# A change to a kernel

A Trainium2 kernel in raw Bass for eight cores. Each change is traced through the code before it is run; then its result is given, and at the end why.

## The inputs

From the reference program:

~~~python
D_MODEL = 1024
BATCH = 16
SEQ = 2048
DEPTH = 1
RET_HEADS = 4
RET_DK = 256
RET_DV = 512
RET_QK_W = RET_HEADS * RET_DK
RET_V_W = RET_HEADS * RET_DV
RET_CHUNK = 128
ROPE_BASE = 10000.0
POOL_WINDOWS = (2, 4, 8, 16)
POOL_GROUPS = 4
POOL_GROUP_W = 256
POOL_W = POOL_GROUPS * POOL_GROUP_W
IN_SIZES = (RET_QK_W, RET_QK_W, RET_V_W, RET_V_W, POOL_W, D_MODEL, D_MODEL)
IN_W = sum(IN_SIZES)
D_FF = 2816
N_MOD = 9
EPS = 1e-6
def setup_inputs(seed: int = 0) -> dict:
    key = jax.random.key(seed)
    ks = jax.random.split(key, 20)
    f = jnp.float32
    def nrm(k, shape, s):
        return jax.random.normal(k, shape, f) * s
    L, D = DEPTH, D_MODEL
    return {
        "x": nrm(ks[0], (BATCH, SEQ, D), 1.0),
        "c": nrm(ks[1], (BATCH, D), 1.0),
        "ada_w": nrm(ks[2], (L, D, N_MOD * D), 0.5 * D ** -0.5),
        "ada_b": nrm(ks[3], (L, N_MOD * D), 0.01),
        "norm_ffn1": 1.0 + nrm(ks[4], (L, D), 0.02),
        "ffn1_w13": nrm(ks[5], (L, D, 2 * D_FF), D ** -0.5),
        "ffn1_w2": nrm(ks[6], (L, D_FF, D), D_FF ** -0.5),
        "norm_mix": 1.0 + nrm(ks[7], (L, D), 0.02),
        "w_in": nrm(ks[8], (L, D, IN_W), D ** -0.5),
        "ret_gn_w": 1.0 + nrm(ks[9], (L, RET_V_W), 0.02),
        "w_ret_branch": nrm(ks[10], (L, RET_V_W, D), RET_V_W ** -0.5),
        "pool_lin": nrm(ks[11], (L, POOL_GROUPS, POOL_GROUP_W, POOL_GROUP_W), POOL_GROUP_W ** -0.5),
        "pool_scale": 1.0 + nrm(ks[12], (L, POOL_W), 0.1),
        "w_pool_branch": nrm(ks[13], (L, POOL_W, D), POOL_W ** -0.5),
        "w_out": nrm(ks[14], (L, D, D), D ** -0.5),
        "norm_ffn2": 1.0 + nrm(ks[15], (L, D), 0.02),
        "ffn2_w13": nrm(ks[16], (L, D, 2 * D_FF), D ** -0.5),
        "ffn2_w2": nrm(ks[17], (L, D_FF, D), D_FF ** -0.5),
        "norm_final": 1.0 + nrm(ks[18], (D,), 0.02),
    }
~~~

## The kernel

This version passes the check below. Parts that the changes do not touch are left out, as marked.

~~~python
import numpy as np
from contextlib import ExitStack
import concourse.bass as bass
import concourse.mybir as mybir
from concourse.bass_utils import run_bass_kernel_spmd
F32 = mybir.dt.float32
BF16 = mybir.dt.bfloat16
U8 = mybir.dt.uint8
AF = mybir.ActivationFunctionType
ALU = mybir.AluOpType
NCORES = 8
D = 1024
SEQ = 2048
BPC = 2
T = 512
NT = SEQ // T
NTILES = BPC * NT
# ... lines 18 to 24 left out
def _consts():
    half = 128
    inv = (1.0 / (10000.0 ** (np.arange(half, dtype=np.float32) / half))).astype(np.float32)
    pos = np.arange(SEQ, dtype=np.float32)
    ang = (pos[None, :] * inv[:, None]).astype(np.float32)
    cosT = np.cos(ang.astype(np.float64)).astype(np.float32)
    sinT = np.sin(ang.astype(np.float64)).astype(np.float32)
    cs = np.stack([cosT.reshape(128, NT, T), sinT.reshape(128, NT, T)], axis=0).transpose(2, 1, 0, 3)
    lg = np.log1p(-(2.0 ** (-5.0 - np.arange(4, dtype=np.float64))))
    idx = np.arange(128, dtype=np.float64)
    ident = np.eye(128, dtype=np.float32)
    mask = np.zeros((128, 4, 128), np.float64)
    for h in range(4):
        mask[:, h, :] = np.where(idx[None, :] >= idx[:, None], np.exp(-lg[h] * (idx[:, None] + 1.0)), 0.0) / 16.0
    kdec = np.zeros((128, 4), np.float64)
    epst = np.zeros((128, 4), np.float64)
    for h in range(4):
        kdec[:, h] = np.exp(lg[h] * (127.0 - idx)) / 16.0
        epst[:, h] = EPS * np.exp(-2.0 * lg[h] * (idx + 1.0))
    rcfix = np.zeros((128, 4, 16), np.float64)
    for g, w in enumerate(WINDOWS):
        rcfix[:, g, :] = (1.0 / np.minimum(np.arange(16) + 1.0, float(w)))[None, :]
    cst = np.concatenate([ident, mask.reshape(128, 512), kdec, epst, rcfix.reshape(128, 64)], axis=1).astype(np.float32)
    cdec = [float(np.exp(lg[h] * 128.0)) for h in range(4)]
    return np.ascontiguousarray(cs), cst, cdec
C_ID, C_MASK, C_KDEC, C_EPS, C_RC, C_END = 0, 128, 640, 644, 648, 712
V_GN, V_PS, V_FIN = 104, 120, 96
class Fill:
    def __init__(self, seq, bank, use):
        self.seq, self.bank, self.use = seq, bank, use
        self.full = seq + 1
        self.free = use + 1
# ... lines 57 to 70 left out
        self.uses[bank] += 1
        assert key not in self.named, key
        self.named[key] = f
        return f
    def __getitem__(self, key):
        return self.named[key if isinstance(key, tuple) else (key,)]
def build_program():
    cs_np, cst_np, cdec = _consts()
    nc = bass.Bass("TRN2", target_bir_lowering=False)
    def din(name, shape, dt=F32):
        return nc.dram_tensor(name, list(shape), dt, kind="ExternalInput").ap()
    x_d = din("x", [NTILES, 128, 8, T])
# ... lines 83 to 88 stand in the diff
    wr_d = din("w_ret", [8, 128, 16, 128])
    pl_d = din("pool_lin_t", [128, 4, 2, 256])
    wp_d = din("w_pool", [4, 128, 2, 1024])
    wo_d = din("w_out", [2, 4, 128, 1024])
    cs_d = din("cossin", [NT, 128, 2, T])
    cst_d = din("cst", [128, C_END])
    out_d = nc.dram_tensor("out", [NTILES, 128, 8, T], F32, kind="ExternalOutput").ap()
    def scr(name, shape):
        return nc.dram_tensor(name, list(shape), BF16, kind="Internal").ap()
    s13 = [scr("s13_0", [11, 128, 4096]), scr("s13_1", [11, 128, 4096])]
    s2 = [scr("s2_0", [8, 128, 2816]), scr("s2_1", [8, 128, 2816])]
    sin_s = scr("s_in", [18, 128, 4096])
# ... lines 101 to 108 left out
    def sb(off, shape, dt):
        n = int(np.prod(shape)) * (2 if dt == BF16 else 4)
        assert off + n <= TOT, (off, n)
        ap = arena[:, off:off + n].bitcast(dt)
        if len(shape) == 2:
            ap = ap.rearrange("p (a b) -> p a b", a=shape[0])
        elif len(shape) == 3:
            ap = ap.rearrange("p (a b c) -> p a b c", a=shape[0], b=shape[1])
        return ap
    def psf(f, c0=0, c1=512):
        return pst[f.bank][:, c0:c1]
    def psh(f, c0=0, c1=1024):
        return pst[f.bank][:, :].bitcast(BF16)[:, c0:c1]
    stF = sb(32768, (4, 2, 512), F32)
    stB = sb(49152, (4, 2, 512), BF16)
    hT = [sb(57344, (8, 512), BF16), sb(65536, (8, 512), BF16)]
    cosv = sb(73728, (512,), F32)
    sinv = sb(75776, (512,), F32)
    cossin = sb(73728, (2, 512), F32)
    cst = sb(77824, (C_END,), F32)
    M0 = 77824 + 4 * C_END
    identb = sb(M0, (128,), BF16)
    onesb = sb(M0 + 256, (128,), BF16)
    vecT = sb(M0 + 512, (128,), F32)
    modT = sb(M0 + 1088, (2, 72), F32)
    Asc = sb(M0 + 1664, (3, 2, 8), F32)
    Gsc = sb(M0 + 1856, (3, 2, 8), F32)
    Uh = sb(M0 + 2048, (8, 16), F32)
    st6 = sb(M0 + 2560, (4, 6), F32)
    mv = sb(M0 + 2656, (4, 2), F32)
    rs4 = sb(M0 + 2688, (4,), F32)
    nb4 = sb(M0 + 2704, (4,), F32)
# ... lines 141 to 146 stand in the diff
    def ring(i, shape):
        return sb(R0 + (i % NRING) * RING_B, shape, BF16)
    def ar(off, shape, dt):
        return sb(A0 + off, shape, dt)
    xT = [sb(0, (8, 512), F32), sb(16384, (8, 512), F32), sb(32768, (8, 512), F32), ar(16384, (8, 512), F32)]
    hid = ar(0, (NS, 512), BF16)
    sa = [ar(22528, (512,), F32), ar(24576, (512,), F32)]
    ofin = ar(26624, (8, 512), F32)
    slot44 = [1024 * i for i in range(16)] + [32768 + 1024 * i for i in range(16)] + [63488 + 1024 * i for i in range(12)]
    hid2 = [[ar(slot44[NS * j + i], (512,), BF16) for i in range(NS)] for j in range(2)]
    sa2 = [ar(75776, (512,), F32), ar(77824, (512,), F32)]
    cb = ar(79872, (2, D), F32)
# ... lines 159 to 164 stand in the diff
    wpf = sb(49152, (2, D), F32)
    wpb = ar(79872, (2, D), BF16)
    wfold = ar(83968, (2, D), BF16)
    sq = ar(49152, (8, 512), BF16)
    sqf = [ar(49152 + 2048 * i, (512,), F32) for i in range(3)]
    sqsum = ar(55296, (512,), F32)
    sqsumb = ar(49152, (512,), BF16)
    rsd = ar(57344, (512,), F32)
    tmpn = [ar(59392, (512,), F32), ar(61440, (512,), F32)]
    qT = ar(0, (8, 512), BF16)
    kT = ar(8192, (8, 512), BF16)
    v_tok = ar(16384, (4, 2048), BF16)
# ... lines 177 to 181 left out
    U = [ar(57344, (2, 528), F32), ar(61568, (2, 528), F32)]
    ptmp = [ar(65792, (2, 528), F32), ar(70016, (2, 528), F32)]
    sig_ar = ar(74240, (8, 512), BF16)
    pooledT = ar(8192, (8, 512), BF16)
    sig_ap = ar(49152, (8, 512), BF16)
    t2 = ar(16384, (8, 512), F32)
    t1 = [ar(0, (512,), F32), ar(2048, (512,), F32)]
    merged = ar(63488, (8, 512), BF16)
    def sem(name):
        return es.enter_context(nc.semaphore(name))
    full = sem("psum_full")
    free = [sem(f"bank_free{i}") for i in range(8)]
# ... lines 194 to 199 stand in the diff
    s_ms = sem("mod_section")
    s_wrl = sem("w_ret_loaded")
    s_wrs = sem("w_ret_scaled")
    s_wrst = [sem("w_ret_stored0"), sem("w_ret_stored1")]
    s_plT = sem("pool_lin_loaded")
    s_wpl = sem("w_pool_loaded")
    s_wps = sem("w_pool_scaled")
    s_wfst = sem("folded_w_pool_stored")
    s_w = [sem(f"ring{i}") for i in range(NRING)]
    s_conv = {}
    for name, n in (("w13_0", 11), ("w2_0", 8), ("in", 18), ("o", 2), ("w13_1", 11), ("w2_1", 8)):
        for blk in range(n):
# ... lines 212 to 241 left out
    ps = Banks()
# ... lines 243 to 278 left out
    nth_sum = {j: i for i, j in enumerate(j for j in job_list if j not in by_pe)}
# ... lines 280 to 298 left out
    slot_of = {key: i for i, (key, _, _) in enumerate(loads)}
# ... lines 300 to 302 left out
    def shift(n, b, dc):
        return modT[:, b, 3 * n * 8 + dc:3 * n * 8 + dc + 1]
    def ada_at(p, step):
        first = 16 if p == 0 else 24 * p
        if p == 0 and step % 4 == 0 and 8 <= step < 40:
            return first + step // 4 - 2
        if p in (1, 2) and step % 5 == 3 and step < 40:
            return first + step // 5
        if p in (1, 2) and step >= 44:
            return first + 8 + step - 44
        return None
    def wret_at(p, step):
        return step // 5 if p == 3 and step % 5 == 3 and step < 40 else None
# ... lines 316 to 322 stand in the diff
            at_load = 0
        elif ada_block[ada_before[j]] < 19:
            at_load = ada_block[ada_before[j]] + 2
# ... lines 326 to 332 stand in the diff
            f = ps.take(*key, bank=bank)
            if f.use:
                e.wait_ge(free[f.bank], f.use)
            return f
        def weights(t, name, blk):
            i = slot_of[t, name, blk]
            e.wait_ge(s_w[i % NRING], 16 * (i // NRING + 1))
            return ring(i, loads[i][2])
        def done_with(t, name, blk, f):
            used_up_to[slot_of[t, name, blk]] = f.full
        def evacuated(*key):
            f = ps[key]
            e.wait_ge(free[f.bank], f.free)
        def norm_sum(j):
            f = begin("norm", *j)
            if j in by_pe:
                for dc in range(8):
                    e.wait_ge(s_sq, 8 * job[j] + dc + 1)
                    i = e.matmul(psf(f), lhsT=onesb, rhs=sq[:, dc, :], start=dc == 0, stop=dc == 7)
            else:
                e.wait_ge(s_sum, 7 * nth_sum[j] + 7)
                i = e.matmul(psf(f), lhsT=onesb, rhs=sqsumb, start=True, stop=True)
            i.then_inc(full, 1)
        def up(t, l, blk, w, sl):
            s = 2 * blk + sl
            for half in range(2):
                f = begin("up", t, l, s, half)
                for dc in range(8):
                    if s == 0 and half == 0:
                        e.wait_ge(s_h, 8 * nth_norm[t, 2 * l] + dc + 1)
                    c0 = half * 256 + sl * 128
                    i = e.matmul(psf(f), lhsT=w[:, dc, c0:c0 + 128], rhs=hT[t % 2][:, dc, :], start=dc == 0, stop=dc == 7)
                i.then_inc(full, 1)
            return f
        def down(t, l, ds, w, hidden):
            f = begin("down", t, l, ds)
            for s in range(NS):
                if ds == 0:
                    evacuated("up", t, l, s, 1)
                i = e.matmul(psf(f), lhsT=w[:, s, :], rhs=hidden(s), start=s == 0, stop=s == NS - 1)
            i.then_inc(full, 1)
            return f
        def fold_pool(g):
# ... lines 376 to 378 left out
            for cc in range(2):
                for n in range(2):
                    f = begin("fold", g, cc, n)
                    for jj in range(2):
                        i = e.matmul(psf(f), lhsT=plT[:, g, jj, cc * 128:(cc + 1) * 128],
                                     rhs=wpb[:, jj, n * 512:(n + 1) * 512], start=jj == 0, stop=jj == 1)
                    i.then_inc(full, 1)
        def ffn_pair(p):
            late = late_norms("J", p)
            for n, (blk, j) in enumerate(up_order(p)):
# ... lines 389 to 420 left out
        def mixer(t):
            h = hT[t % 2]
            held = {}
            def project(name, i, blk0, bank=None):
# ... lines 425 to 427 left out
                f = begin(name, t, i, bank=bank)
                for dc in range(8):
                    if name == "q" and i == 0:
                        e.wait_ge(s_h, 8 * nth_norm[t, 1] + dc + 1)
                    m = e.matmul(psf(f), lhsT=held[name][:, dc, i % 4 * 128:(i % 4 + 1) * 128], rhs=h[:, dc, :],
# ... lines 433 to 436 left out
            def k_tokens(c, bank):
                if (4 * t + c) % 16 == 15:
                    return
                f = begin("kt", t, c, bank=bank)
# ... lines 441 to 445 left out
            def scores(c, bank):
                f = begin("score", t, c, bank=bank)
                cs = slice(c * 128, (c + 1) * 128)
                for hd in range(4):
                    for fi in range(2):
                        fc = 2 * hd + fi
                        m = e.matmul(psf(f, hd * 128, (hd + 1) * 128), lhsT=kT[:, fc, cs], rhs=qT[:, fc, cs],
                                     start=fi == 0, stop=fi == 1)
                m.then_inc(full, 1)
            def heads_out(c):
                k = 4 * t + c
                for hd in range(4):
                    f = begin("o", t, c, hd, bank=hd)
# ... lines 459 to 462 left out
                    m = e.matmul(psf(f), lhsT=S_sb[c % 2][:, hd * 128:(hd + 1) * 128],
                                 rhs=v_tok[:, c, hd * 512:(hd + 1) * 512], start=True, stop=k % 16 == 0)
                    for dc in range(2 if k % 16 else 0):
                        if dc == 0:
                            e.wait_ge(s_stb, copies(k - 1, hd))
                        m = e.matmul(psf(f), lhsT=qT[:, 2 * hd + dc, c * 128:(c + 1) * 128], rhs=stB[:, hd, dc, :],
                                     start=False, stop=dc == 1)
                    m.then_inc(full, 1)
            def state_add(c, hd):
# ... lines 472 to 475 left out
                for dc in range(2):
                    f = begin("st", t, c, hd, dc, bank="high")
                    e.matmul(psf(f), lhsT=kd[:, hd, dc * 128:(dc + 1) * 128],
                             rhs=v_tok[:, c, hd * 512:(hd + 1) * 512], start=True, stop=True).then_inc(full, 1)
            def heads_transposed(c, u, bank):
                f = begin("ot", t, c, u, bank=bank)
# ... lines 482 to 492 left out
            for nb in range(4):
                w = weights(t, "in", 4 + nb)
                for c in range(4):
                    f = begin("v", t, 4 * nb + c)
                    for dc in range(8):
                        m = e.matmul(psf(f), lhsT=h[:, dc, c * 128:(c + 1) * 128], rhs=w[:, dc, :],
# ... lines 499 to 533 left out
            for blk in range(4):
                w = weights(t, "r", blk)
                for dl in range(2):
                    f = begin("yr", t, 2 * blk + dl)
                    if blk == 0 and dl == 0:
                        evacuated("ot", t, 3, 1)
                    for ec in range(16):
                        m = e.matmul(psf(f), lhsT=w[:, dl, ec, :], rhs=sgT[:, ec, :], start=ec == 0, stop=ec == 15)
                    m.then_inc(full, 1)
                done_with(t, "r", blk, f)
            for blk in range(2):
                w = weights(t, "p", blk)
                for dl in range(4):
                    f = begin("yp", t, 4 * blk + dl)
                    for kc in range(8):
# ... lines 549 to 553 left out
                        m = e.matmul(psf(f), lhsT=w[:, kc, dl * 128:(dl + 1) * 128], rhs=pooledT[:, kc, :],
                                     start=kc == 0, stop=kc == 7)
                    m.then_inc(full, 1)
                done_with(t, "p", blk, f)
            for blk in range(2):
                w = weights(t, "o", blk)
                for dl in range(4):
                    f = begin("wo", t, 4 * blk + dl)
                    for kc in range(8):
                        if blk == 0 and dl == 0:
                            e.wait_ge(s_mg, 8 * t + kc + 1)
                        m = e.matmul(psf(f), lhsT=w[:, kc, dl * 128:(dl + 1) * 128], rhs=merged[:, kc, :],
# ... lines 566 to 572 stand in the diff
                ffn_pair(t)
            elif kind == "M":
                mixer(t)
            else:
                ffn(t)
        norm_sum((NTILES - 1, 3))
    @block.sync
    def _(e):
        at = 0
        def ring_load():
            nonlocal at
            (t, name, blk), src, shape = loads[at]
            if at >= NRING:
                e.wait_ge(full, used_up_to[at - NRING])
            if t == 0:
                if name == "r":
                    for i in range(2):
                        e.wait_ge(s_wrst[i], 16 * 4)
                elif name == "p":
                    e.wait_ge(s_wfst, 16 * 8)
                else:
                    e.wait_ge(s_conv[name, blk], 16)
            e.dma_start(out=ring(at, shape), in_=src).then_inc(s_w[at % NRING], 16)
# ... lines 596 to 608 stand in the diff
            e.dma_start(out=sr[i], in_=wrb[i % 2]).then_inc(s_wrst[i % 2], 16)
        def wp_load(g):
            if g:
                e.wait_ge(s_wps, 2 * g)
            else:
                e.wait_ge(s_wrs, 8)
            e.dma_start(out=wpf, in_=wp_d[g]).then_inc(s_wpl, 16)
        def fold_store(g):
            for cc in range(2):
                kc = 2 * g + cc
                for n in range(2):
                    f = ps["fold", g, cc, n]
                    e.wait_ge(free[f.bank], f.free)
                e.dma_start(out=sp_s[:, :, kc * 512:(kc + 1) * 512].rearrange("b p c -> p b c"),
                            in_=wfold[:, cc, :].rearrange("p (b c) -> p b c", b=2)).then_inc(s_wfst, 16)
        def x_load(j, half):
            t, n = j
            b = xbuf(j)
            if n == 2 and t >= 2:
                e.wait_ge(s_fo, 8 * nth_final[t - 2, 3] + 4 * half + 4)
            elif x_use(j) > 1:
                e.wait_ge(s_xs[b][half], 16 * (x_use(j) - 1))
            if n:
                e.wait_ge(s_xs[xbuf((t, n - 1))][half], 16 * x_use((t, n - 1)))
            src = xs_d if n else x_d
            e.dma_start(out=xT[b][:, 4 * half:4 * half + 4, :], in_=src[t][:, 4 * half:4 * half + 4, :]).then_inc(
                s_x[b][half], 16)
        def x_store(j, half):
            t, n = j
            b = xbuf(j)
            f = ps["wo", t, 4 * half + 3] if n else ps["down", t, 0, 4 * half + 3]
            e.wait_ge(free[f.bank], f.free)
            e.dma_start(out=xs_d[t][:, 4 * half:4 * half + 4, :], in_=xT[b][:, 4 * half:4 * half + 4, :]).then_inc(
                s_xs[b][half], 16)
        def beside(k, n):
# ... lines 644 to 650 left out
            if before and before[0] == "F":
# ... lines 652 to 654 left out
                if n in (10, 12):
                    for j in late_norms(kind, t):
                        x_load(j, (n - 10) // 2)
            elif kind == "M":
                first = 4 if t else 1
                if n in (first, first + 1):
                    for j in late_norms(kind, t):
                        x_load(j, n - first)
            elif n in (5, 6):
                for j in late_norms(kind, t):
                    x_load(j, n - 5)
            if kind == "J":
                for j in ada_loads.get(19 * t + n, []):
                    ada_load(j)
# ... lines 669 to 677 left out
                        fold_store(0)
            if kind == "M" and t == 0:
                if n == 1:
                    wp_load(3)
                if n in (0, 2, 4):
                    fold_store(1 + n // 2)
                if n == 3:
                    f = ps["fold", 3, 1, 1]
                    e.wait_ge(full, f.full)
                    e.dma_start(out=cossin, in_=cs_d[0]).then_inc(s_cs, 16)
        def store(t, dc):
            e.wait_ge(s_fo, 8 * nth_final[t, 3] + dc + 1)
# ... lines 690 to 702 stand in the diff
        for k, (kind, t) in enumerate(stages):
            if kind == "M" and t:
                e.wait_ge(s_rt, 8 * t)
                e.wait_ge(s_ro, 16 * t)
                e.dma_start(out=cossin, in_=cs_d[t % NT]).then_inc(s_cs, 16)
            for n in range(26 if kind == "M" else 19):
                if k or n >= 2:
                    ring_load()
                beside(k, n)
        for dc in range(8):
            store(NTILES - 1, dc)
        e.wait_ge(s_out, 16 * 8 * NTILES)
    @block.scalar
    def _(e):
        def square(j, dc):
# ... lines 718 to 722 left out
            e.activation(out=sq[:, dc, :] if j in by_pe else sqf[dc % 3], in_=xT[xbuf(j)][:, dc, :], func=AF.Square, bias=0.0,
                         scale=1.0).then_inc(s_sq, 1)
# ... lines 725 to 728 left out
        def root(j):
# ... lines 730 to 737 left out
            e.activation(out=rsd, in_=psf(f), func=AF.Sqrt, bias=EPS, scale=1.0).then_inc(free[f.bank], 1)
        def affine(j, dc):
            t, n = j
            e.wait_ge(s_xn, 8 * nth_norm[j] + dc + 1)
            if j == (0, 0):
                e.activation(out=hT[0][:, dc, :], in_=normed_at(j, dc), func=AF.Identity, scale=1.0,
                             bias=shift(0, 0, dc)).then_inc(s_h, 1)
                return
            e.activation(out=hT[t % 2][:, dc, :], in_=normed_at(j, dc), func=AF.Identity, scale=Asc[:, n, t // NT, dc:dc + 1],
                         bias=shift(n, t // NT, dc)).then_inc(s_h, 1)
        def silu(t, l, s, dst, last):
            f = ps["up", t, l, s, 0]
            e.wait_ge(full, f.full)
            if last:
                g = ps[last]
                e.wait_ge(free[g.bank], g.free)
            e.activation(out=dst, in_=psf(f), func=AF.Silu, bias=0.0, scale=1.0).then_inc(free[f.bank], 1)
        def folded(g):
# ... lines 756 to 759 left out
            for cc in range(2):
                for n in range(2):
                    f = ps["fold", g, cc, n]
                    e.wait_ge(full, f.full)
                    e.copy(out=wfold[:, cc, n * 512:(n + 1) * 512], in_=psf(f)).then_inc(free[f.bank], 1)
        def ffn_pair(p):
            late = late_norms("J", p)
            done = []
            for n, (blk, j) in enumerate(up_order(p)):
# ... lines 769 to 783 left out
            if late[0][1] == 1:
                e.wait_ge(s_mods, 3)
# ... lines 786 to 799 left out
        def ffn(t):
# ... lines 801 to 807 left out
            for ds in range(8):
# ... lines 809 to 813 left out
                e.wait_ge(free[f.bank], f.free)
# ... lines 815 to 817 left out
        def mixer(t):
# ... lines 819 to 821 left out
            if t == 0:
                for half in range(2):
                    e.wait_ge(s_xs[3][half], 16 * 2)
            for i in range(16):
# ... lines 826 to 828 left out
                e.copy(out=v_tok[:, c, nb * 512:(nb + 1) * 512], in_=psf(f)).then_inc(free[f.bank], 1)
                if i == 8:
                    root(late)
                if i >= 12:
                    if late == (0, 2) and i == 12:
                        e.wait_ge(s_mods, 5)
                    affine(late, 2 * i - 24)
                    affine(late, 2 * i - 23)
            def gate(i):
                f = ps["g", t, i]
                e.wait_ge(full, f.full)
                e.activation(out=sgT[:, i, :], in_=psf(f), func=AF.Silu, bias=0.0, scale=1.0).then_inc(free[f.bank], 1)
            def pool_in(i):
# ... lines 842 to 846 left out
                e.copy(out=U[g % 2][:, i % 2, 16:528], in_=psf(f)).then_inc(free[f.bank], 1)
            def sigmoid(name, dst, i):
                f = ps[name, t, i]
                e.wait_ge(full, f.full)
                e.activation(out=dst[:, i, :], in_=psf(f), func=AF.Sigmoid, bias=0.0, scale=1.0).then_inc(
                    free[f.bank], 1)
# ... lines 853 to 859 left out
            def head_norm(c, hd):
# ... lines 861 to 865 left out
                e.activation(out=on_t[c % 2][:, hd, :], in_=psf(f), func=AF.Identity, scale=rs4[:, hd:hd + 1],
                             bias=nb4[:, hd:hd + 1]).then_inc(free[f.bank], 1)
            for c in range(4):
                fill(c, 0)
                fill(c, 1)
                e.wait_ge(s_vq, 4 * t + c + 1)
                e.activation(out=sq4, in_=vq4, func=AF.Sqrt, bias=0.0, scale=1.0).then_inc(s_sq4, 1)
                fill(c, 2)
                head_norm(c, 0)
                head_norm(c, 1)
                fill(c, 3)
                head_norm(c, 2)
                head_norm(c, 3)
                for i in range(4, 8):
                    fill(c, i)
            for i in range(8):
# ... lines 882 to 887 stand in the diff
        e.wait_ge(s_mods, 1)
        for dc in range(8):
            affine((0, 0), dc)
        for dc in range(8):
            square_next((1, 0), dc)
        for kind, t in stages:
            if kind == "J":
                ffn_pair(t)
            elif kind == "M":
                mixer(t)
            else:
                ffn(t)
        root((NTILES - 1, 3))
    @block.vector
    def _(e):
        def add_square(j, dc):
# ... lines 904 to 909 left out
            e.tensor_tensor(out=sqsumb if dc == 7 else sqsum, in0=sqf[0] if dc == 1 else sqsum, in1=sqf[dc % 3],
                            op=ALU.add).then_inc(s_sum, 1)
        def recip(j):
            f = ps[("norm",) + j]
            e.wait_ge(free[f.bank], f.free)
            e.reciprocal(out=rsd, in_=rsd).then_inc(s_rsd, 1)
        def final(j, dc):
            if dc == 0:
                e.wait_ge(s_rsd, job[j] + 1)
                if nth_final[j]:
                    e.wait_ge(s_out, 16 * 8 * nth_final[j])
            e.scalar_tensor_tensor(out=ofin[:, dc, :], in0=xT[xbuf(j)][:, dc, :], scalar=vecT[:, V_FIN + dc:V_FIN + dc + 1],
                                   in1=rsd, op0=ALU.mult, op1=ALU.mult).then_inc(s_fo, 1)
        def ada(j):
# ... lines 924 to 930 stand in the diff
                                       op1=ALU.mult, accum_out=modR[:, b, j:j + 1]).then_inc(s_ad, 1)
# ... lines 932 to 938 stand in the diff
            e.wait_ge(s_ms, i + 1)
            if i % 3 == 1:
                e.scalar_tensor_tensor(out=Asc[:, n, :, :], in0=modT[:, :, 8 * i:8 * i + 8], scalar=1.0,
                                       in1=vecT[:, 72 + 8 * n:80 + 8 * n].unsqueeze(1).broadcast_to([128, 2, 8]),
                                       op0=ALU.add, op1=ALU.mult).then_inc(s_mods, 1)
            elif i % 3 == 2:
                e.tensor_scalar(out=Gsc[:, n, :, :], in0=modT[:, :, 8 * i:8 * i + 8],
                                scalar1=0.5 if n != 1 else 1.0, scalar2=None, op0=ALU.mult).then_inc(s_mods, 1)
        def scale_w_ret(i):
            e.wait_ge(s_wrl, 16 * (i + 1))
            if i >= 2:
                e.wait_ge(s_wrst[i % 2], 16 * (i // 2))
            e.tensor_tensor(out=wrb[i % 2], in0=wrf, in1=vecT[:, V_GN:V_GN + 16].unsqueeze(2).broadcast_to([128, 16, 128]),
                            op=ALU.mult).then_inc(s_wrs, 1)
        def scale_w_pool(g):
            e.wait_ge(s_wpl, 16 * (g + 1))
# ... lines 955 to 959 left out
            for jj in range(2):
                e.tensor_scalar(out=wpb[:, jj, :], in0=wpf[:, jj, :],
                                scalar1=vecT[:, V_PS + 2 * g + jj:V_PS + 2 * g + jj + 1],
                                scalar2=None, op0=ALU.mult).then_inc(s_wps, 1)
        def product(t, l, s, silu, dst):
            f, g = ps["up", t, l, s, 0], ps["up", t, l, s, 1]
            e.wait_ge(free[f.bank], f.free)
            e.wait_ge(full, g.full)
            e.tensor_tensor(out=dst, in0=silu, in1=psf(g), op=ALU.mult).then_inc(free[g.bank], 1)
        def residual(t, l, ds):
# ... lines 970 to 972 left out
            e.scalar_tensor_tensor(out=x[:, ds, :], in0=psf(f), scalar=Gsc[:, 2 * l, t // NT, ds:ds + 1], in1=x[:, ds, :],
                                   op0=ALU.mult, op1=ALU.add).then_inc(free[f.bank], 1)
        def ffn_pair(p):
# ... lines 976 to 983 left out
            for n, (blk, j) in enumerate(up_order(p)):
                for sl in range(2):
                    step, s = 2 * n + sl, 2 * blk + sl
                    product(2 * p + j, 0, s, sa2[step % 2], hid2[j][s])
                    if p == 0 and step == 1:
                        recip((1, 0))
                    if 20 <= step < 28:
                        add_square(late[0], step - 20)
                    if step == 34:
                        recip(late[0])
# ... lines 994 to 996 left out
            if p == 0:
                e.wait_ge(s_mods, 2)
            for q in range(16):
                residual(2 * p + q % 2, 0, q // 2)
                if q == 5 and len(late) > 1:
                    recip(late[1])
                between(44 + q)
        def ffn(t):
            early, late = early_norm("F", t), late_norms("F", t)
            for s in range(NS):
                product(t, 1, s, sa[s % 2], hid[:, s, :])
                if early and s == 3:
                    recip(early)
# ... lines 1010 to 1013 left out
            for ds in range(8):
                residual(t, 1, ds)
                if late and ds == 0:
                    recip(late[0])
# ... lines 1018 to 1021 left out
        def rope(t, name, j):
            for hd in range(4):
# ... lines 1024 to 1029 left out
                e.tensor_tensor(out=r[0], in0=psf(f1), in1=cosv, op=ALU.mult)
                e.tensor_tensor(out=r[1], in0=psf(f2), in1=sinv, op=ALU.mult).then_inc(s_rt, 1)
                e.tensor_tensor(out=r[2], in0=psf(f1), in1=sinv, op=ALU.mult).then_inc(free[f1.bank], 1)
                e.tensor_tensor(out=r[3], in0=psf(f2), in1=cosv, op=ALU.mult).then_inc(free[f2.bank], 1)
# ... lines 1034 to 1036 left out
        def mixer(t):
            b = t // NT
            x = xT[t % 2]
            def decayed_keys(c):
                if (4 * t + c) % 16 != 15:
                    f = ps["kt", t, c]
                    e.wait_ge(full, f.full)
                    e.tensor_tensor(out=kd, in0=psh(f).rearrange("p (a b) -> p a b", a=4),
                                    in1=cst[:, C_KDEC:C_KDEC + 4].unsqueeze(2).broadcast_to([128, 4, 256]),
                                    op=ALU.mult).then_inc(free[f.bank], 1)
                f = ps["score", t, c]
                e.wait_ge(full, f.full)
                e.tensor_tensor(out=S_sb[c % 2], in0=psf(f), in1=cst[:, C_MASK:C_MASK + 512], op=ALU.mult).then_inc(
                    free[f.bank], 1)
            def head_stats(c):
# ... lines 1052 to 1055 left out
                for hd in range(4):
                    f = ps["o", t, c, hd]
                    e.wait_ge(full, f.full)
                    e.bn_stats(out=st6[:, hd, :], in_=psf(f)).then_inc(s_bs, 1)
# ... lines 1060 to 1065 left out
                e.tensor_tensor(out=vq4, in0=mv[:, :, 1], in1=cst[:, C_EPS:C_EPS + 4], op=ALU.add).then_inc(s_vq, 1)
            def head_scales(c):
                k = 4 * t + c
                e.wait_ge(s_sq4, k + 1)
                if k:
                    f = ps["o", t, c - 1, 3] if c else ps["o", t - 1, 3, 3]
                    e.wait_ge(free[f.bank], f.free)
                e.reciprocal(out=rs4, in_=sq4).then_inc(s_rcp, 1)
                e.wait_ge(s_rcp, k + 1)
                e.scalar_tensor_tensor(out=nb4, in0=mv[:, :, 0], scalar=-1.0, in1=rs4, op0=ALU.mult,
                                       op1=ALU.mult).then_inc(s_rs4, 1)
            def state(c, hd):
# ... lines 1078 to 1080 left out
                for dc in range(2):
                    f = ps["st", t, c, hd, dc]
                    e.wait_ge(full, f.full)
                    if k % 16 == 0:
                        if k:
                            e.wait_ge(s_stb, copies(k - 2, hd))
                        else:
                            for half in range(2):
                                e.wait_ge(s_xs[2][half], 16 * 2)
                        e.tensor_copy(out=stF[:, hd, dc, :], in_=psf(f)).then_inc(free[f.bank], 1)
                        continue
                    e.wait_ge(s_stb, copies(k - 1, hd))
                    e.scalar_tensor_tensor(out=stF[:, hd, dc, :], in0=stF[:, hd, dc, :], scalar=cdec[hd], in1=psf(f),
                                           op0=ALU.mult, op1=ALU.add).then_inc(free[f.bank], 1)
            def state_copy(c, hd):
                if (4 * t + c) % 16 == 15:
                    return
                for dc in range(2):
                    f = ps["st", t, c, hd, dc]
                    e.wait_ge(free[f.bank], f.free)
                e.tensor_copy(out=stB[:, hd, :, :], in_=stF[:, hd, :, :]).then_inc(s_stb, 1)
            def gated(c, u):
                f = ps["ot", t, c, u]
                sg = sgT[:, 8 * u:8 * u + 8, c * 128:(c + 1) * 128]
                if c == 0:
                    g = ps["g", t, 8 * u + 7]
                    e.wait_ge(free[g.bank], g.free)
                e.wait_ge(full, f.full)
                e.tensor_tensor(out=sg, in0=psh(f).rearrange("p (a b) -> p a b", a=8), in1=sg, op=ALU.mult).then_inc(
                    free[f.bank], 1)
            def pooled(g):
                w = WINDOWS[g]
                e.wait_ge(s_pw, 4 * t + g + 1)
                e.scalar_tensor_tensor(out=pooledT[:, 2 * g:2 * g + 2, :], in0=ptmp[g % 2][:, :, 16:528], scalar=1.0 / w,
                                       in1=U[g % 2][:, :, 16:528], op0=ALU.mult, op1=ALU.subtract).then_inc(s_pd, 1)
# ... lines 1116 to 1118 left out
            recip(late_norms("M", t)[0])
# ... lines 1120 to 1144 left out
            for i in range(8):
# ... lines 1146 to 1148 left out
                e.wait_ge(free[g.bank], g.free)
                e.tensor_tensor(out=t2[:, i, :], in0=psf(f), in1=sig_ar[:, i, :], op=ALU.mult).then_inc(free[f.bank], 1)
            for i in range(8):
# ... lines 1152 to 1154 left out
                e.wait_ge(free[g.bank], g.free)
                if i >= 2:
                    e.wait_ge(s_mg, 8 * t + i - 1)
                if i == 0:
                    g = ps["yr", t, 7]
                    e.wait_ge(free[g.bank], g.free)
                e.tensor_tensor(out=t1[i % 2], in0=psf(f), in1=sig_ap[:, i, :], op=ALU.mult).then_inc(free[f.bank], 1)
                e.wait_ge(free[f.bank], f.free)
                e.tensor_tensor(out=merged[:, i, :], in0=t1[i % 2], in1=t2[:, i, :], op=ALU.add).then_inc(s_mg, 1)
            for ds in range(8):
                f = ps["wo", t, ds]
                e.wait_ge(full, f.full)
                e.scalar_tensor_tensor(out=x[:, ds, :], in0=psf(f), scalar=Gsc[:, 1, b, ds:ds + 1], in1=x[:, ds, :],
                                       op0=ALU.mult, op1=ALU.add).then_inc(free[f.bank], 1)
        e.wait_ge(s_const, 48)
# ... lines 1170 to 1179 stand in the diff
                e.wait_ge(s_rsd, 1)
            e.scalar_tensor_tensor(out=normed_at((0, 0), dc), in0=xT[0][:, dc, :], scalar=Asc[:, 0, 0, dc:dc + 1], in1=rsd,
                                   op0=ALU.mult, op1=ALU.mult).then_inc(s_xn, 1)
        for kind, t in stages:
            if kind == "J":
                ffn_pair(t)
            elif kind == "M":
                mixer(t)
            else:
                ffn(t)
        recip((NTILES - 1, 3))
        for dc in range(8):
            final((NTILES - 1, 3), dc)
    @block.gpsimd
    def _(e):
# ... lines 1195 to 1205 left out
        def normed(j):
            n = nth_norm[j]
            e.wait_ge(s_rsd, job[j] + 1)
            for dc in range(8):
                if n >= 2:
                    e.wait_ge(s_h, 8 * n + dc - 1)
                e.tensor_tensor(out=normed_at(j, dc), in0=xT[xbuf(j)][:, dc, :], in1=rsd, op=ALU.mult).then_inc(s_xn, 1)
        def mixer(t):
            b, tt = t // NT, t % NT
            for j, dst in enumerate((qT, kT)):
                name = "qk"[j]
                for hd in range(4):
# ... lines 1218 to 1222 left out
                    e.wait_ge(free[f2.bank], f2.free)
                    e.tensor_tensor(out=dst[:, 2 * hd + 1, :], in0=r[2], in1=r[3], op=ALU.add).then_inc(s_ro, 1)
# ... lines 1225 to 1244 left out
            for g, wdt in enumerate(WINDOWS):
                Ug = U[g % 2]
                f = ps["u", t, 2 * g + 1]
                e.wait_ge(free[f.bank], f.free)
# ... lines 1249 to 1252 left out
                for j in range(g + 1):
# ... lines 1254 to 1261 left out
                    i = e.tensor_tensor(out=dst[:, :, lag:528], in0=cur[:, :, lag:528], in1=cur[:, :, 0:528 - lag],
                                        op=ALU.add)
# ... lines 1264 to 1269 left out
                    lag *= 2
                if tt == 0:
                    e.wait_ge(s_pw, 4 * t + g + 1)
                    if 4 * b + g:
                        e.wait_ge(s_pf, 4 * b + g)
                    fix = cst[:, C_RC + g * 16:C_RC + (g + 1) * 16].unsqueeze(1).broadcast_to([128, 2, 16])
                    e.tensor_tensor(out=t16, in0=cur[:, :, 16:32], in1=fix, op=ALU.mult).then_inc(s_pfx, 1)
                    e.wait_ge(s_pfx, 4 * b + g + 1)
                    e.wait_ge(s_pd, 4 * t + g + 1)
                    e.tensor_tensor(out=pooledT[:, 2 * g:2 * g + 2, 0:16], in0=t16, in1=Ug[:, :, 16:32],
                                    op=ALU.subtract).then_inc(s_pf, 1)
                if g < 2:
                    halo_in(g + 2)
# ... lines 1283 to 1291 stand in the diff
        for kind, t in stages:
            if kind == "M":
                mixer(t)
                continue
            if kind == "J" and t in (1, 2):
                for i in range(9):
                    blk, j = up_order(t)[2 * i]
# ... lines 1299 to 1305 stand in the diff
    es.close()
    return nc, (cs_np, cst_np)
_CACHE = {}
def kernel(x, c, ada_w, ada_b, norm_ffn1, ffn1_w13, ffn1_w2, norm_mix, w_in, ret_gn_w, w_ret_branch, pool_lin,
           pool_scale, w_pool_branch, w_out, norm_ffn2, ffn2_w13, ffn2_w2, norm_final):
    f = lambda a: np.ascontiguousarray(np.asarray(a, dtype=np.float32))
    if "nc" not in _CACHE:
        _CACHE["nc"] = build_program()
    nc, (cs, cst) = _CACHE["nc"]
    x = f(x)
    c = f(c)
    vecs = np.concatenate([f(ada_b).reshape(72, 128), f(norm_ffn1).reshape(8, 128), f(norm_mix).reshape(8, 128),
                           f(norm_ffn2).reshape(8, 128), f(norm_final).reshape(8, 128), f(ret_gn_w).reshape(16, 128),
                           f(pool_scale).reshape(8, 128)], axis=0)
    def rows(w, n, width):
        k = w.shape[0] // 128
        return np.ascontiguousarray(w.reshape(k, 128, n, width).transpose(2, 1, 0, 3))
    def quarters(w):
        n = w.shape[0]
        return np.ascontiguousarray(w.reshape(n, 128, 4, -1).transpose(0, 2, 1, 3))
    def up(w):
# ... lines 1327 to 1332 stand in the diff
        "pool_lin_t": np.ascontiguousarray(f(pool_lin)[0].reshape(4, 256, 2, 128).transpose(3, 0, 2, 1)),
        "w_pool": np.ascontiguousarray(f(w_pool_branch)[0].reshape(4, 2, 128, D).transpose(0, 2, 1, 3)),
        "w_out": quarters(rows(f(w_out)[0], 2, 512)),
        "cossin": cs, "cst": cst,
    }
    in_maps = []
    for i in range(NCORES):
# ... lines 1340 to 1345 stand in the diff
    outs = [np.asarray(r["out"]).reshape(NTILES, 128, 8, T).transpose(0, 3, 2, 1).reshape(BPC, SEQ, D)
            for r in res.results]
    return np.ascontiguousarray(np.concatenate(outs, axis=0)).astype(np.float32)
~~~

## The check

Each version is built for the chip and then run in the instruction-level simulator with its race detector on. The run must end, and the outputs must be finite and agree with the reference within bounds. A version can fail by a data race, a semaphore race, a deadlock, NaN or inf, wrong values, a read of memory that it has not written, or a refusal by the build. The simulator fills memory that was never written with NaN and refuses most reads of bytes that still belong to an earlier tile.

## Change 1, to the kernel above

~~~diff
--- before.py
+++ after.py
@@ -83,6 +83,8 @@
     c_d = din("c_rows", [1, 2 * D])
     vecs_d = din("vecs", [128, 128])
     adaw_d = din("ada_w", [72, 128, D])
+    adak_d = din("ada_w_scale1", [8, 128, D])
+    ck_d = din("c_cols", [128, 16])
     w13_d = [din("ffn1_w13", [11, 4, 128, 1024]), din("ffn2_w13", [11, 4, 128, 1024])]
     w2_d = [din("ffn1_w2", [8, 4, 128, 704]), din("ffn2_w2", [8, 4, 128, 704])]
     win_d = din("w_in", [18, 4, 128, 1024])
@@ -141,6 +143,7 @@
     sq4 = sb(M0 + 2720, (4,), F32)
     vq4 = sb(M0 + 2736, (4,), F32)
     t16 = sb(M0 + 2752, (2, 16), F32)
+    ck = sb(M0 + 2752, (8, 2), F32)
     modR = sb(M0 + 2048, (2, 72), F32)
     R0 = M0 + 2880
     A0 = R0 + NRING * RING_B
@@ -159,6 +162,8 @@
     cb_flat = ar(79872, (2 * D,), F32)
     junk = [sb(73728, (D,), BF16), sb(75776, (D,), BF16)]
     adab = [sb(49152, (D,), F32), sb(53248, (D,), F32)] + [ar(4096 * i, (D,), F32) for i in range(4)]
+    adak = [sb(16384 + 4096 * i, (8, 128), F32) for i in range(8)]
+    ck_flat = sb(M0 + 2752, (16,), F32)
     wrf = sb(49152, (16, 128), F32)
     wrb = [ar(79872, (16, 128), BF16), ar(83968, (16, 128), BF16)]
     plT = sb(73728, (4, 2, 256), BF16)
@@ -194,6 +199,9 @@
     s_const = sem("const_loaded")
     s_id = sem("ident_ready")
     s_cact = sem("c_ready")
+    s_ck = sem("c_columns_loaded")
+    s_ckact = sem("c_columns_ready")
+    s_adak = [sem(f"ada_scale1_{i}") for i in range(8)]
     s_mods = sem("mod_scales")
     s_ada = [sem(f"ada_buffer{i}") for i in range(6)]
     s_ad = sem("ada_product")
@@ -316,7 +324,10 @@
     ada_buffer = [j % 6 if j < 16 else j % 2 for j in range(72)]
     ada_block = {ada_at(p, step): 19 * p + (step // 4 if step < 44 else 11 + (step - 44) // 2)
                  for p in range(3) for step in range(60)}
-    ada_before = [max([i for i in range(j) if ada_buffer[i] == ada_buffer[j]], default=None) for j in range(72)]
+    ada_order = [j for j in range(72) if j // 8 != 1]
+    nth_ada = {j: i for i, j in enumerate(ada_order)}
+    ada_before = {j: max([i for i in ada_order if i < j and ada_buffer[i] == ada_buffer[j]], default=None)
+                  for j in ada_order}
     ada_loads = {}
     for j in range(16, 72):
         if ada_before[j] < 16:
@@ -326,7 +337,7 @@
         else:
             at_load = ada_block[ada_before[j]] + 5
         ada_loads.setdefault(at_load, []).append(j)
-    ada_use = [ada_buffer[:j].count(ada_buffer[j]) for j in range(72)]
+    ada_use = {j: sum(i < j and ada_buffer[i] == ada_buffer[j] for i in ada_order) for j in ada_order}
     @block.tensor
     def _(e):
         def begin(*key, bank=None):
@@ -566,7 +577,19 @@
                                      start=kc == 0, stop=kc == 7)
                     m.then_inc(full, 1)
                 done_with(t, "o", blk, f)
+        def first_scale(js):
+            f = ps["scale1"] if js[0] else begin("scale1")
+            for j in js:
+                e.wait_ge(s_adak[j], 16)
+                for dc in range(8):
+                    i = e.matmul(psf(f, 2 * j, 2 * j + 2), lhsT=adak[j][:, dc, :], rhs=ck[:, dc, :], start=dc == 0,
+                                 stop=dc == 7)
+            if js[-1] == 7:
+                i.then_inc(full, 1)
         e.wait_ge(s_id, 2)
+        e.wait_ge(s_ckact, 1)
+        first_scale(range(3))
+        first_scale(range(3, 8))
         norm_sum((0, 0))
         for kind, t in stages:
             if kind == "J":
@@ -596,13 +619,13 @@
             at += 1
         def ada_load(j):
             if ada_use[j]:
-                e.wait_ge(s_ad, 2 * ada_before[j] + 2)
+                e.wait_ge(s_ad, 2 * nth_ada[ada_before[j]] + 2)
             e.dma_start(out=adab[ada_buffer[j]], in_=adaw_d[j]).then_inc(s_ada[ada_buffer[j]], 16)
         def wr_load(i):
             if i:
                 e.wait_ge(s_wrs, i)
             else:
-                e.wait_ge(s_ad, 2 * 72)
+                e.wait_ge(s_ad, 2 * 64)
             e.dma_start(out=wrf, in_=wr_d[i]).then_inc(s_wrl, 16)
         def wr_store(i):
             e.wait_ge(s_wrs, i + 1)
@@ -690,13 +713,15 @@
             e.dma_start(out=out_d[t][:, dc, :], in_=ofin[:, dc, :]).then_inc(s_out, 16)
         for o, i in ((cb_flat, c_d.partition_broadcast(128)), (cst, cst_d), (vecT, vecs_d)):
             e.dma_start(out=o, in_=i).then_inc(s_const, 16)
-        for j in range(4):
+        e.dma_start(out=ck_flat, in_=ck_d).then_inc(s_ck, 16)
+        for j in range(8):
             ada_load(j)
-        for half in range(2):
-            x_load((0, 0), half)
-        for j in range(4, 16):
-            ada_load(j)
+            e.dma_start(out=adak[j].rearrange("p a b -> p (a b)"), in_=adak_d[j]).then_inc(s_adak[j], 16)
+            if j == 2:
+                for half in range(2):
+                    x_load((0, 0), half)
         ring_load()
+        e.wait_ge(full, ps["scale1"].full)
         for half in range(2):
             x_load((1, 0), half)
         ring_load()
@@ -882,6 +907,8 @@
                 sigmoid("ap", sig_ap, i)
         e.wait_ge(s_const, 48)
         e.activation(out=cb_flat, in_=cb_flat, func=AF.Silu, bias=0.0, scale=1.0).then_inc(s_cact, 1)
+        e.wait_ge(s_ck, 16)
+        e.activation(out=ck_flat, in_=ck_flat, func=AF.Silu, bias=0.0, scale=1.0).then_inc(s_ckact, 1)
         for dc in range(8):
             square_next((0, 0), dc)
         root((0, 0))
@@ -924,7 +951,7 @@
             buf = ada_buffer[j]
             e.wait_ge(s_ada[buf], 16 * (ada_use[j] + 1))
             for b in range(BPC):
-                n = 2 * j + b
+                n = 2 * nth_ada[j] + b
                 if n >= 2:
                     e.wait_ge(s_ad, n - 1)
                 e.scalar_tensor_tensor(out=junk[b], in0=adab[buf], scalar=1.0, in1=cb[:, b, :], op0=ALU.mult,
@@ -932,7 +959,7 @@
             if j % 8 != 7:
                 return
             i, n = j // 8, j // 24
-            e.wait_ge(s_ad, 2 * j + 2)
+            e.wait_ge(s_ad, 2 * nth_ada[j] + 2)
             e.tensor_tensor(out=modT[:, :, 8 * i:8 * i + 8], in0=modR[:, :, 8 * i:8 * i + 8],
                             in1=vecT[:, 8 * i:8 * i + 8].unsqueeze(1).broadcast_to([128, 2, 8]),
                             op=ALU.add).then_inc(s_ms, 1)
@@ -1170,10 +1197,17 @@
         e.tensor_copy(out=identb, in_=cst[:, C_ID:C_ID + 128]).then_inc(s_id, 1)
         e.memset(onesb, 1.0 / D).then_inc(s_id, 1)
         e.wait_ge(s_cact, 1)
-        for j in range(16):
+        for j in range(8):
             ada(j)
-            if j == 7:
-                recip((0, 0))
+        recip((0, 0))
+        f = ps["scale1"]
+        e.wait_ge(full, f.full)
+        e.tensor_tensor(out=modT[:, :, 8:16], in0=psf(f, 0, 16).rearrange("p (j b) -> p b j", b=2),
+                        in1=vecT[:, 8:16].unsqueeze(1).broadcast_to([128, 2, 8]), op=ALU.add).then_inc(s_ms, 1)
+        e.wait_ge(s_ms, 2)
+        e.scalar_tensor_tensor(out=Asc[:, 0, :, :], in0=modT[:, :, 8:16], scalar=1.0,
+                               in1=vecT[:, 72:80].unsqueeze(1).broadcast_to([128, 2, 8]), op0=ALU.add,
+                               op1=ALU.mult).then_inc(s_mods, 1)
         for dc in range(8):
             if dc == 0:
                 e.wait_ge(s_mods, 1)
@@ -1283,9 +1317,9 @@
                 else:
                     cast_at(3 * t + g - 1)
         conv(w13_d[0], s13[0], "w13_0", [0])
-        e.wait_ge(s_ad, 2 * 5)
+        e.wait_ge(s_ad, 2 * 3)
         conv(w13_d[0], s13[0], "w13_0", [1])
-        e.wait_ge(s_ad, 2 * 10)
+        e.wait_ge(s_ad, 2 * 6)
         conv(w13_d[0], s13[0], "w13_0", range(2, 11))
         conv(w2_d[0], s2[0], "w2_0", range(8))
         normed((1, 0))
@@ -1299,7 +1333,7 @@
                     e.wait_ge(full, ps["up", 2 * t + j, 0, 2 * blk, 1].full)
                     conv(win_d, sin_s, "in", [9 * t - 9 + i])
             if (kind, t) == ("J", 3):
-                e.wait_ge(s_ad, 2 * 72)
+                e.wait_ge(s_ad, 2 * 64)
                 e.dma_start(out=plT, in_=pl_d).then_inc(s_plT, 16)
             for j in late_norms(kind, t):
                 normed(j)
@@ -1327,6 +1361,8 @@
         return quarters(np.ascontiguousarray(w.reshape(8, 128, 2, 11, 256).transpose(3, 1, 0, 2, 4)))
     shared = {
         "vecs": np.ascontiguousarray(vecs.T),
+        "ada_w_scale1": np.ascontiguousarray(
+            f(ada_w)[0][:, D:2 * D].reshape(8, 128, 8, 128).transpose(2, 1, 0, 3)).reshape(8, 128, D),
         "ada_w": np.ascontiguousarray(f(ada_w)[0].T).reshape(72, 128, D), "ffn1_w13": up(f(ffn1_w13)[0]), "ffn2_w13": up(f(ffn2_w13)[0]),
         "ffn1_w2": quarters(rows(f(ffn1_w2)[0], 8, 128)), "ffn2_w2": quarters(rows(f(ffn2_w2)[0], 8, 128)),
         "w_in": quarters(rows(f(w_in)[0], 18, 512)), "w_ret": rows(f(w_ret_branch)[0], 8, 128),
@@ -1340,6 +1376,8 @@
         m = dict(shared)
         xi = x[i * BPC:(i + 1) * BPC].reshape(NTILES, T, 8, 128)
         m["x"] = np.ascontiguousarray(xi.transpose(0, 3, 2, 1))
+        m["c_cols"] = np.ascontiguousarray(
+            c[i * BPC:(i + 1) * BPC].reshape(BPC, 8, 128).transpose(2, 1, 0).reshape(128, 16))
         m["c_rows"] = np.ascontiguousarray(c[i * BPC:(i + 1) * BPC].reshape(1, BPC * D))
         in_maps.append(m)
     res = run_bass_kernel_spmd(nc, in_maps, core_ids=list(range(NCORES)))
~~~

### Trace

1. The hunks in order.
- DRAM inputs `adak_d` [8,128,1024] and `ck_d` [128,16].
- SBUF `ck` at M0+2752, the address of `t16`.
- `adak[0..7]` at 16384+4096*i, with `ck_flat` over `ck`.
- Semaphores `s_ck`, `s_ckact`, `s_adak[0..7]`.
- `ada_order` omits j=8..15; `nth_ada`, `ada_before` and `ada_use` are rebuilt.
- Tensor queue: `first_scale`, a PSUM fill keyed "scale1", placed before `norm_sum((0, 0))`.
- Sync queue: `s_ad` thresholds renumbered; start-up loads reordered; a wait on `full` before `x_load((1, 0))`.
- Scalar queue: a second Silu, on `ck_flat`.
- Vector queue: `ada` renumbered; the start-up loop covers 8 blocks; the new block 1 of `modT` is read from PSUM.
- Gpsimd queue: thresholds 3, 6 and 64.
- Host: two new arrays.

2. Does the host layout match the matmul? `ada_w` columns D:2D are reshaped to (dc, p, j, m) and transposed to (j, p, dc, m). `lhsT=adak[j][:, dc, :]` is therefore [p, m] for chunk dc. `c_cols` transposes (b, dc, p) to (p, dc, b), and `ck` is (8, 2), so `rhs=ck[:, dc, :]` is [p, b]. The output at columns 2j..2j+2 is [m, b]. The Vector read uses "p (j b) -> p b j", which matches `modT[:, :, 8:16]`, and the bias `vecT[:, 8:16]` is the one `ada` would have added. The values are right.

3. Are the operands legal? Stationary [128,128] fp32 and moving [128,2] fp32 are in SBUF, and the output is fp32 in one PSUM bank. The eight groups run one after another in disjoint columns. The Trainium skill's PSUM page says that `first_mm` clears only bits, not data, so a finished group j keeps its sums when group j+1 starts. The Vector add has one PSUM input and one SBUF input. Legal.

4. Do the new SBUF bytes collide?
- `adak` covers 16384..49152, which is `xT[1]` and `xT[2]`.
- `xT[0]` ends at 16384, so the early `x_load((0, 0), half)` stays clear; `adab[0]` begins at 49152.
- `x_load((1, 0), half)` follows `e.wait_ge(full, ps["scale1"].full)`, and that count is raised by the last matmul, j=7, dc=7. Matmuls complete in program order, so all reads of `adak` are over. Later sync loads into `xT[2]` stand behind the same wait.
- `ck` takes 64 bytes, inside the 128 of `t16` and below R0 = M0+2880. `t16` is written in the mixer, far behind these matmuls.

5. Who writes `ck` before PE reads it? The DMA increments `s_ck` by 16, Scalar waits for 16, the Silu increments `s_ckact`, and PE waits for `s_ckact` at 1. Each `adak[j]` has its own semaphore at 16. Ordered.

6. Do the `s_ad` numbers hold? There are 64 blocks times 2 increments, so the waits of `2 * 64` are reachable. Block j=16 has nth 8, so n=16 and it waits for 15, as a running sequence should. `ada_before[6]` is 0: the load waits for s_ad 2. `ada_before[16]` is 6 (both in buffer 0): it waits for 14. Buffer 0 is used by 0, 6, 16, so `ada_use[16]` is 2 and the Vector wait is 48, matching three DMAs. The gpsimd waits of 6 and 12 lie under the 16 reached at start-up. These close.

7. Do `s_ms` and `s_mods` keep their counts? `ada(7)` raises `s_ms` to 1 and the new add raises it to 2, which `e.wait_ge(s_ms, 2)` meets. `ada(23)` has i=2, makes it 3 and waits for i+1 = 3. `s_mods` reaches 1 with the new `Asc`, as before. Closed.

8. Can start-up itself stall? Sync issues ada 0..5 with `adak` and the constants before its first conditional wait, at j=6. That wait needs ada(0), which needs `s_cact` and thus `s_const`, already issued. Then the `full` wait needs all of `s_adak`, also issued. PE waits for `s_id` 2, which Vector raises before any `ada`. `ring_load` needs the first conv, which stands first on the gpsimd queue. No cycle here.

9. Is the new PSUM fill released? `begin("scale1")` calls `ps.take`, whose printed line is `self.uses[bank] += 1`; `Fill` has `self.free = use + 1`. The contract of a fill is one increment of `full` by PE and one of `free[f.bank]` by its reader. For example, `root` ends in `.then_inc(free[f.bank], 1)`, and so do `silu` and `residual`; `product` ends in `.then_inc(free[g.bank], 1)` for the fill g that it reads. The reader of "scale1" is the add into `modT[:, :, 8:16]`, and it ends in `.then_inc(s_ms, 1)`. The next Vector instruction increments `s_mods`. No printed line increments `free` for this fill, and the unchanged lines left out cannot name a key that the change introduces.

10. Does anything need that count? Let the bank be b. "scale1" is the very first take, so its use is 0 and it waits for nothing. The next take of b has use 1, and `begin` executes `if f.use: e.wait_ge(free[f.bank], f.use)`, that is free[b] >= 1. Fills on other banks raise other semaphores. Later fills on b are issued by PE only after this wait, and their readers wait for a `full` count that PE has not reached. So free[b] stays 0.

11. Is b surely taken again? The choice of bank in `take` is left out, but one tile has dozens of fills: in each pair of tiles 44 "up" fills per tile go through eight banks, and "o" names banks 0 to 3. All the fills stand in PE's queue, and a fill can avoid b only by leaving one of eight banks idle for the whole kernel. Under any rotating choice the reuse falls early in stage J 0. PE then waits for ever; Vector and Scalar stop on `full`, sync stops on `used_up_to`, and gpsimd stops on counts from those engines.

12. Could a race be met first? A new candidate is PE's overwrite of bank b against the Vector read of "scale1". The wait in step 10 never lets that write start. The Scalar and Vector accesses at start-up are ordered by steps 4, 5 and 7.

13. Weighing: layout, legality, aliasing and the renumbered counters all close. One fault remains, and it lies on every schedule: the evacuation of "scale1" signals `s_ms` instead of the bank's `free` semaphore, leaving that count one short for the next user of the bank. The forecast is a hang of the tensor queue at its first reuse of that bank. The remaining doubt lies in the unseen body of `take`.

Verdict before the run: it deadlocks (chance of passing: 6 in 100).

### Result

The version deadlocked.

~~~text
DeadlockException: Deadlock detected!
simulate(): machine quiescent with 5 timeline(s) still parked — deadlock:
  Core 0: PE waits for ACT, ACT waits for PE.
  Core 0: PE is stuck at I-202 (EventSemaphore, just before kernel.py:375): bank_free0 (Sem101) is 0 and must be >= 1. ACT I-22230 (Activation, kernel.py:779) would add 1, but comes 122 instructions after I-22108, where ACT is stuck; 209 more instructions would add to it.
  Core 0: ACT is stuck at I-22108 (EventSemaphore, just before kernel.py:779): psum_full (Sem100) is 8 and must be >= 10. PE I-210 (Matmult, kernel.py:375) would add 1, but comes 8 instructions after I-202, where PE is stuck; 2134 more instructions would add to it.
  Core 0: SP is stuck at I-20615 (EventSemaphore, just before kernel.py:623): ada_product (Sem129) is 16 and must be >= 18. DVE I-25520 (TensorScalarPtr, kernel.py:957) would add 1, but comes 22 instructions after I-25498, where DVE is stuck; 111 more instructions would add to it.
  Core 0: PL is stuck at I-31171 (EventSemaphore, just before kernel.py:1246): rms_reciprocal (Sem222) is 2 and must be >= 3. DVE I-25652 (Reciprocal, kernel.py:942) would add 1, but comes 154 instructions after I-25498, where DVE is stuck; 29 more instructions would add to it.
  Core 0: DVE is stuck at I-25498 (EventSemaphore, just before kernel.py:995): psum_full (Sem100) is 8 and must be >= 9. PE I-210 (Matmult, kernel.py:375) would add 1, but comes 8 instructions after I-202, where PE is stuck; 2134 more instructions would add to it.
~~~

## Trying a fix

Step 9 already names the fault: the reader of "scale1" raises only s_ms, never free. PE at I-202 sees bank_free0 at 0, needing 1; ACT and DVE then park at psum_full 8. A repair must supply that increment and either keep s_ms at 2, because ada(23) waits for 3, or recount the `s_ms` waits.

~~~diff
--- before.py
+++ after.py
@@ -1203,5 +1203,7 @@
         f = ps["scale1"]
         e.wait_ge(full, f.full)
-        e.tensor_tensor(out=modT[:, :, 8:16], in0=psf(f, 0, 16).rearrange("p (j b) -> p b j", b=2),
+        e.tensor_copy(out=modR[:, :, 8:16], in_=psf(f, 0, 16).rearrange("p (j b) -> p b j", b=2)).then_inc(free[f.bank], 1)
+        e.wait_ge(free[f.bank], f.free)
+        e.tensor_tensor(out=modT[:, :, 8:16], in0=modR[:, :, 8:16],
                         in1=vecT[:, 8:16].unsqueeze(1).broadcast_to([128, 2, 8]), op=ALU.add).then_inc(s_ms, 1)
         e.wait_ge(s_ms, 2)
~~~

The copy gives bank 0 its missing count, and the wait orders the add behind the copy. The add still raises s_ms, so later waits on it keep their numbers. Columns 8:16 of modR are free, because ada now skips those blocks, and no space is added. The remaining risk is a race that the early hang hid, for instance over the bytes of adak or ck, or in a left-out line; steps 4 to 7 make that unlikely. Chance of passing: 87 in 100.

The patched version passed the check.

The run confirms that bank 0 was short of one count and that no second fault that the check can find lay behind the hang; the patched version was not run on a chip. The patch cures the fault and keeps the whole change. It gives up only the direct read of PSUM by the add, with one more Vector copy and its wait. The add itself could raise `free[f.bank]` instead, if the wait right behind it, `e.wait_ge(s_ms, 2)`, became `e.wait_ge(free[f.bank], f.free)` and the later `s_ms` waits were recounted.

## Why change 1 failed

The deciding rule is the code's own: each fill taken by `begin` owes its bank one `free` increment, because the next user of the bank runs `if f.use: e.wait_ge(free[f.bank], f.use)`. Before the change these lines needed no such count, since `ada` formed block 1 of `modT` from `modR` in SBUF.

A chip would be harmed too (not run): the wait is an ordinary semaphore wait, and the Trainium skill's page on debugging hangs names unsatisfiable semaphore waits as a usual cause.

The trace in hindsight. Step 9 decided it: no `free` increment for "scale1", and no left-out line of the old code can name the new key. Steps 10 and 11 carried it to the first reuse of the bank in stage J 0, as the message shows.

One false detail stands in step 11: "sync stops on `used_up_to`". SP stopped on `ada_product`, 16 where 18 is needed. That is the wait `2 * nth_ada[ada_before[j]] + 2` of a load whose buffer was last used by j = 16, with nth 8.

Step 11 also rested on the left-out body of `take`. The result settles that doubt: the bank was 0 and was taken again once `psum_full` stood at 8. The forecast of a PE stall is confirmed, and the pass of the patched version shows that steps 2 to 7 missed no second fault that the check can find.

To carry over. When a change adds a PSUM fill through a bank allocator that counts uses, check that the bank's free semaphore gains the count owed for that fill, from its last reader or from something ordered after it. A count on the semaphore of the result does not supply it. If that reader's increment moves, recount the waits on the semaphore it leaves.
